# A change to a kernel

A Trainium2 kernel in Tile. Each change is traced through the code before it is run; then its result is given, and at the end why.

## The inputs

From the reference program:

~~~python
D_MODEL = 1024
BATCH = 1
SEQ = 512
DEPTH = 1
DEC_BATCH = 8
DEC_SEQ = 4
PAST_LEN = 4096
PAGE_SIZE = 128
D_RNN = D_MODEL
N_LRU_BLOCKS = 8
LRU_BLOCK = D_RNN // N_LRU_BLOCKS
CONV_LRU = 4
LRU_C = 8.0
N_HEADS = 8
N_KV = 2
HEAD_DIM = D_MODEL // N_HEADS
WINDOW = 128
N_BUCKETS = 32
MAX_EXACT = N_BUCKETS // 2
MAX_DISTANCE = 128
D_FF = 4 * D_MODEL
CONV_FF = 3
EPS = 1e-6
Q_COLS = N_HEADS * HEAD_DIM
KV_COLS = N_KV * HEAD_DIM
IN_COLS = D_RNN + Q_COLS + 2 * KV_COLS + 2 * D_MODEL
kernel_name = "hawk_swa_sink_convffn_step"
_drawn_inputs = setup_inputs
def setup_inputs(seed: int = 0) -> dict:
    key = jax.random.key(seed)
    ks = jax.random.split(key, 32)
    nrm = lambda k, shape, s: s * jax.random.normal(k, shape, jnp.float32)
    u = jax.random.uniform(ks[20], (DEPTH, D_RNN), jnp.float32, 0.9, 0.999)
    sa = u ** (1.0 / LRU_C)
    return {
        "x_prompt": nrm(ks[0], (BATCH, SEQ, D_MODEL), 1.0),
        "x_sample": nrm(ks[1], (DEC_BATCH, DEC_SEQ, D_MODEL), 1.0),
        "state_lru_h": nrm(ks[2], (DEPTH, DEC_BATCH, D_RNN), 0.5),
        "state_lru_conv": nrm(ks[3], (DEPTH, DEC_BATCH, CONV_LRU - 1, D_RNN), 1.0),
        "cache_win_k": nrm(ks[4], (DEPTH, DEC_BATCH, WINDOW, N_KV, HEAD_DIM), 1.0),
        "cache_win_v": nrm(ks[5], (DEPTH, DEC_BATCH, WINDOW, N_KV, HEAD_DIM), 1.0),
        "state_ffn_conv": nrm(ks[6], (DEPTH, DEC_BATCH, CONV_FF - 1, 2 * D_FF), 1.0),
        "norm_mix_pre": 1.0 + nrm(ks[7], (DEPTH, D_MODEL), 0.05),
        "norm_mix_post": 1.0 + nrm(ks[8], (DEPTH, D_MODEL), 0.05),
        "norm_ffn_pre": 1.0 + nrm(ks[9], (DEPTH, D_MODEL), 0.05),
        "norm_ffn_post": 1.0 + nrm(ks[10], (DEPTH, D_MODEL), 0.05),
        "w_in": nrm(ks[11], (DEPTH, D_MODEL, IN_COLS), D_MODEL ** -0.5),
        "conv_lru_w": nrm(ks[12], (DEPTH, CONV_LRU, D_RNN), CONV_LRU ** -0.5),
        "conv_lru_b": nrm(ks[13], (DEPTH, D_RNN), 0.01),
        "lru_wr": nrm(ks[14], (DEPTH, N_LRU_BLOCKS, LRU_BLOCK, LRU_BLOCK), LRU_BLOCK ** -0.5),
        "lru_br": nrm(ks[15], (DEPTH, D_RNN), 0.1),
        "lru_wi": nrm(ks[16], (DEPTH, N_LRU_BLOCKS, LRU_BLOCK, LRU_BLOCK), LRU_BLOCK ** -0.5),
        "lru_bi": nrm(ks[17], (DEPTH, D_RNN), 0.1),
        "lru_lambda": jnp.log(sa) - jnp.log1p(-sa),
        "w_lru_o": nrm(ks[18], (DEPTH, D_RNN, D_MODEL), D_RNN ** -0.5),
        "w_attn_o": nrm(ks[19], (DEPTH, Q_COLS, D_MODEL), Q_COLS ** -0.5),
        "w_out": nrm(ks[21], (DEPTH, D_MODEL, D_MODEL), D_MODEL ** -0.5),
        "attn_sink": nrm(ks[22], (DEPTH, N_HEADS), 1.0),
        "rel_bias": nrm(ks[23], (N_BUCKETS, N_HEADS), 0.5),
        "w_up": nrm(ks[24], (DEPTH, D_MODEL, 2 * D_FF), D_MODEL ** -0.5),
        "ffn_conv_w": nrm(ks[25], (DEPTH, CONV_FF, 2 * D_FF), CONV_FF ** -0.5),
        "ffn_conv_b": nrm(ks[26], (DEPTH, 2 * D_FF), 0.01),
        "w_down": nrm(ks[27], (DEPTH, D_FF, D_MODEL), D_FF ** -0.5),
    }
def setup_inputs(seed=0):
    import zlib
    import numpy as np
    out = dict(_drawn_inputs(seed))
    spreads = {}
    factors = {'ffn_conv_b': 6.958}
    for name, (base, spread) in spreads.items():
        noise = np.random.default_rng([zlib.crc32(name.encode()), seed]).standard_normal(out[name].shape)
        drawn = base * np.exp(spread * noise) if base else spread * noise
        out[name] = __import__('jax').numpy.asarray(drawn.astype(out[name].dtype))
    for name, factor in factors.items():
        out[name] = (out[name] * factor).astype(out[name].dtype)
    return out
~~~

## The kernel

This version passes the check below. Parts that the changes do not touch are left out, as marked.

~~~python
import math
from contextlib import ExitStack
import numpy as np
import concourse.bass as bass
import concourse.tile as tile
from concourse import mybir
from concourse.masks import make_identity
from concourse._compat import with_exitstack
F32 = mybir.dt.float32
F32R = mybir.dt.float32r
AF = mybir.ActivationFunctionType
ALU = mybir.AluOpType
AX = mybir.AxisListType
P = 128
D = 1024
KD = D // P
SEQ = 512
DB = 8
DT = 4
NS = DB * DT
NT = SEQ + NS
HALF = ((0, 256), (256, NT))
HALF2 = ((0, 272), (272, NT))
HN = 272
BP = SEQ - HN
# ... lines 26 to 31 left out
FLAT = SEQ + 7 * DB
FLATU = SEQ + 6 * DB
NEG = -1.0e30
EPS = 1e-6
SCALE = HD ** -0.5
SKEY = 2 * WIN + NKV * NS
S_BUFS = 53
W_BUFS = 12
# ... lines 40 to 45 stand in the diff
LOADS = 10
E_BUFS = 5
RG_APART = 0
APART = ()
DN_BUFS = 2
SUMS = (4, 3)
# ... lines 52 to 57 left out
EARLY = 4
PLAIN = 6
FB = (1.0,)
LASTS = 6
HELD = 5
TY = 1
# ... lines 64 to 70 stand in the diff
KEEP = 3
FILL = 1
TURNED = 8
GATES = (51, 53, 55, 57, 72, 73, 74, 75)
EXPS = (60, 61, 62, 63, 78, 79, 80, 81)
SCANS = (64, 65, 67, 69, 82, 83, 85, 86)
# ... lines 77 to 81 left out
def _shape_constants():
# ... lines 83 to 87 left out
    for tq in range(DT):
        for kv in range(NKV):
# ... lines 90 to 95 left out
            for b in range(DB):
                for tk in range(DT):
                    dd = tq - tk
                    if 0 <= dd < WIN:
                        col = 2 * WIN + kv * NS + b * DT + tk
# ... lines 101 to 105 left out
    return {
# ... lines 107 to 109 left out
        "c_hsel": np.ascontiguousarray(hsel.reshape(NH, P).T),
    }
@with_exitstack
def hawk_step(ctx, tc, I, O):
    nc = tc.nc
    act, dve, pool, pe = nc.scalar, nc.vector, nc.gpsimd, nc.tensor
    keep = ctx.enter_context(tc.tile_pool(name="const", bufs=1))
    sp = ctx.enter_context(tc.tile_pool(name="slots", bufs=S_BUFS))
    wp = ctx.enter_context(tc.tile_pool(name="wsplit", bufs=W_BUFS))
    tp = ctx.enter_context(tc.tile_pool(name="temps", bufs=T_BUFS))
# ... lines 120 to 122 left out
    psx = ctx.enter_context(tc.tile_pool(name="psx", bufs=5, space=bass.MemoryType.PSUM))
    drp = ctx.enter_context(tc.tile_pool(name="scratch", bufs=1, space=bass.MemoryType.DRAM))
    ctx.enter_context(tc.manual_schedule(engines={pe.engine}))
    mixer = ExitStack()
    cp = mixer.enter_context(tc.tile_pool(name="mixer_const", bufs=1))
    mixer.enter_context(tc.manual_schedule(engines={act.engine, dve.engine, pool.engine}))
# ... lines 129 to 135 stand in the diff
        return psm.tile([P, 512], F32, tag="mm", name=name)
    def PX(name):
        return psx.tile([P, 512], F32, tag="aux", name=name)
    def SM(name, shape, tag="sm"):
        return smp.tile(shape, F32, tag=tag, name=name)
    def f32(ap):
        return ap.bitcast(F32)
    def mm(out, l, r, start, stop):
        pe.matmul(out, l, r, start=start, stop=stop)
    def sub(out, a, b):
        dve.tensor_tensor(out=out, in0=a, in1=b, op=ALU.subtract)
    def mul(out, a, b):
        dve.tensor_tensor(out=out, in0=a, in1=b, op=ALU.mult)
    def add(out, a, b):
        dve.tensor_tensor(out=out, in0=a, in1=b, op=ALU.add)
    def stt(out, a, s_, b, op0, op1):
        dve.scalar_tensor_tensor(out=out, in0=a, scalar=s_, in1=b, op0=op0, op1=op1)
    side, now, serial, late, last, mids, after, taps = [], [0], [0], [], [], [], [], []
    def start_at(t, gen):
        serial[0] += 1
        side.append([t, serial[0], gen])
# ... lines 157 to 162 left out
    def tick(target=0, dt=1):
# ... lines 164 to 166 left out
        split = [wsplit_hi(u) for u in wclaim(target)]
# ... lines 168 to 177 left out
        for f in last:
            f()
        last.clear()
# ... lines 181 to 185 left out
    ident = keep.tile([P, P], F32, name="ident")
    make_identity(nc, ident)
# ... lines 188 to 206 left out
    in_slots = {("out", c) for c in range(3, 8)} | {("in", c) for c in qkv_order[3:FIRST]}
    wraw, wunits, wnext = {}, {}, [0]
    def wname(i):
        return "_".join(str(z) for z in order[i])
    def wload(i):
        key = order[i]
        raw = wraw[i] = rp.tile([P, KD, P], F32, tag="raw", name="raw_" + wname(i))
        if key[0] == "wg":
            for z, nme in enumerate(("lru_wr", "lru_wi")):
                nc.sync.dma_start(out=raw[:, 4 * z:4 * z + 4, :],
                                  in_=I[nme][0, 4 * key[1]:4 * key[1] + 4].rearrange("n c d -> c n d"))
        else:
            nc.sync.dma_start(out=raw, in_=wsrc(key))
    def wclaim(target):
        target = min(target, 2 * len(order))
        for i in range(len(wraw), min(len(order), (target + 1) // 2 + 2)):
            if target:
                wload(i)
        got = list(range(wnext[0], target))
        wnext[0] = max(wnext[0], target)
        return got
    def wsplit_hi(un, eng=None):
        i, u = un // 2, un % 2
        hl = []
        for x in "hl":
            if order[i] in in_slots:
                t_ = S(f"w{x}{u}_{wname(i)}", F32R)[:, 0:512]
                t_ = t_.rearrange("p (k n) -> p k n", k=4)
            else:
                t_ = wp.tile([P, 4, P], F32R, tag="w", name=f"w{x}{u}_{wname(i)}")
            hl.append(t_)
        raw = wraw[i][:, 4 * u:4 * u + 4, :]
        if eng is None:
            act.activation(hl[0], raw, AF.Copy)
# ... lines 241 to 244 left out
    def wsplit_lo(raw, hl, eng=None):
        (eng or dve).tensor_tensor(out=hl[1], in0=raw, in1=f32(hl[0]), op=ALU.subtract)
    def upto(key, a, look):
        return 2 * (wpos[key] + look) + a + 1
    class Full:
        def __init__(self, name, half=HALF):
            self.name, self.half, self.t = name, half, {}
        def alloc(self, k):
            new = S if k or self.name not in APART else (lambda nm, dt: cp.tile([P, SLOT], dt, name=nm))
            self.t[k] = (new(f"{self.name}H{k}", F32R), new(f"{self.name}L{k}", F32R))
            return self.t[k]
        def get(self, k, a, j):
            lo, hi = self.half[a]
            return self.t[k][j][:, lo:hi]
    class Pairs:
# ... lines 260 to 262 left out
        def get(self, k, a, j):
            if (k // 2, a) not in self.t:
                self.t[k // 2, a] = [S(f"{self.name}{x}{k // 2}_{a}", F32R) for x in "HL"]
            return self.t[k // 2, a][j][:, (k % 2) * HN:(k % 2 + 1) * HN]
    def mmhalf_low_last(ps, key, X, a):
        wh, wl = ([wunits[2 * wpos[key] + k // 4][j][:, k % 4, :] for k in range(KD)] for j in range(2))
        n = X.half[a][1] - X.half[a][0]
        for k in range(KD):
            mm(ps[:, :n], wh[k], X.get(k, a, 0), k == 0, False)
            mm(ps[:, :n], wh[k], X.get(k, a, 1), False, False)
# ... lines 273 to 275 left out
        for k in range(KD):
            mm(ps[:, :n], wl[k], X.get(k, a, 0), False, k == KD - 1)
    def mmhalf(ps, key, X, a, ks=range(KD)):
        n = X.half[a][1] - X.half[a][0]
        for k in ks:
            wh, wl = (wunits[2 * wpos[key] + k // 4][j][:, k % 4, :] for j in range(2))
            xh, xl = X.get(k, a, 0), X.get(k, a, 1)
            mm(ps[:, :n], wh, xh, k == 0, False)
            mm(ps[:, :n], wh, xl, False, False)
            mm(ps[:, :n], wl, xh, False, k == KD - 1)
    def step(key, X, a, done, target=None, look=2, quick=False):
        first_ = key == order[0] and a == 0
        ps = first_ps if first_ else PM("pm" + "_".join(str(z) for z in key) + f"_{a}")
        if first_:
            pass
        elif quick:
            mmhalf(ps, key, X, a, range(4))
            now[0] += 0.5
            sides()
            mmhalf(ps, key, X, a, range(4, 8))
            done(a, ps)
        elif len(wunits) <= 2 * FIRST and a == 0 and key in order[1:FIRST]:
            mmhalf_low_last(ps, key, X, a)
        else:
            mmhalf(ps, key, X, a)
        tick(upto(key, a, look) if target is None else target, 0.5 if quick else 1)
        if first_:
            after.append(lambda: mids.insert(1, lambda: done(a, ps)))
        elif not quick:
            (last if len(wunits) <= 2 * FIRST and a == 0 else late).append(lambda: done(a, ps))
    xp = I["x_prompt"][0]
    xs = I["x_sample"].rearrange("b t d -> (b t) d")
    TOK = [(i * P, P, xp[i * P:(i + 1) * P, :]) for i in range(4)] + [(SEQ, NS, xs)]
    rows_a = cp.tile([96, P], F32, name="rows_a")
# ... lines 310 to 316 stand in the diff
            xt[i, z] = S(f"x{i}_{z}")
            nc.sync.dma_start(out=xt[i, z][:n, 0:512], in_=src[:, 512 * z:512 * z + 512])
    raw0 = wraw[0] = rp.tile([P, KD, P], F32, tag="raw", name="raw_" + wname(0))
    for z in range(2):
        xload(0, (z,))
        xload(1, (z,))
        nc.sync.dma_start(out=raw0[:, 4 * z:4 * z + 4, :], in_=wsrc(order[0])[:, 4 * z:4 * z + 4, :])
    wload(1)
    wload(2)
    relx = cp.tile([P, NH], F32, name="relx")
    pool.memset(relx, 0.0)
    nc.sync.dma_start(out=relx[:NBK, :], in_=I["rel_bias"])
    ohp = T("ohp")[:, 0:WIN]
# ... lines 330 to 338 stand in the diff
    pw = PM("ps_warm")
    ps0 = PX("ps_rows_a0")
    def dummy(z):
        mm(pw[:, (z % 4) * P:(z % 4 + 1) * P], ones, ones, True, True)
    for z in range(WARM):
        dummy(z)
    pe.transpose(ps0[:, 0:8], rows_a[0:8, :], ident[0:8, 0:8])
    for z in range(KEEP):
        dummy(z)
    G_PRE, G_POST, G_FPRE, G_FPOST, C_W, C_B, C_BR, C_BI, C_LAM = 0, 8, 16, 24, 32, 64, 72, 80, 88
    def newton_rstd(r, v, s_, sq):
        act.activation(s_, sq, AF.Sqrt, scale=1.0 / D, bias=epst)
        dve.tensor_scalar(v, sq, 1.0 / D, EPS, ALU.mult, ALU.add)
        dve.reciprocal(r, s_)
        mul(s_, r, r)
        stt(s_, s_, -0.5, v, ALU.mult, ALU.mult)
        stt(r, s_, 1.5, r, ALU.add, ALU.mult)
    h = Full("h")
    for k in range(KD):
# ... lines 358 to 360 left out
    def xsquare(i, z, on_act):
        n = TOK[i][1]
        j_, x_, o_ = T(f"jk{i}_{z}")[:n, 0:512], xt[i, z][:n, 0:512], ss[:n, z, i:i + 1]
        if on_act:
            act.activation(j_, x_, AF.Square, accum_out=o_)
        else:
            dve.scalar_tensor_tensor(out=j_, in0=x_, scalar=1.0, in1=x_, op0=ALU.mult, op1=ALU.mult, accum_out=o_)
    def xsquares(i):
        xsquare(i, 0, True)
        xsquare(i, 1, False)
    def xrstd(lo, hi):
        c = slice(lo, hi)
        add(ss[:, 0, c], ss[:, 0, c], ss[:, 1, c])
        newton_rstd(ss[:, 1, c], ss[:, 3, c], ss[:, 2, c], ss[:, 0, c])
# ... lines 375 to 384 stand in the diff
    u0, u1 = wclaim(2)
    first_ps = PM("pm_first")
    def first_mm(k, i0, i1, start=False, stop=False):
        mm(first_ps[:, :256], wunits[k // 4][i0][:, k % 4, :], h.get(k, 0, i1), start, stop)
    ps_ta = []
    def turn_a(z):
        for k in range(4 * z, 4 * z + 4):
            if not z:
                ps_ta.append(PX(f"ps_ta{k}"))
            for q in range(2):
                pe.transpose(turned_a(k)[:, q * P:(q + 1) * P], xtile(q, k), ident)
    def turned_a(k):
        return ps_ta[k % 4][:, k // 4 * 256:k // 4 * 256 + 256]
    def first_low(z):
        for k in range(4 * z, 4 * z + 4):
            first_mm(k, 1, 0, stop=k == KD - 1)
# ... lines 401 to 403 left out
    for z in range(2):
        for k in range(4 * z, 4 * z + 4):
            hsplit(k, 0, turned_a(k))
# ... lines 407 to 412 left out
                first_mm(k - 1, 0, 1)
        if z == 0:
            turn_a(1)
            for k in range(4):
                first_mm(k, 0, 1)
            first_low(0)
# ... lines 419 to 447 stand in the diff
        t0 = TOK[i0][0]
        spans = [(TOK[i][0] - t0, TOK[i][1], i) for i in range(i0, i1)]
        n = spans[-1][0] + spans[-1][1]
        last.append(lambda: xrstd(i0, i1))
        for o, w, i in spans:
            last.append(lambda o=o, w=w, i=i: dve.tensor_scalar(dg[:, o:o + w], ident[:, :w], ss[:, 1, i:i + 1], None,
                                                                ALU.mult))
        yield
        def spread_roots():
            ps = PX(f"ps_rep{i0}")
            mm(ps[:, 0:n], ones, dg[:, 0:n], True, True)
            if not i0:
                mm(ps[:NH, 256:256 + WIN], relx, ohp, True, True)
                ps_ohp.append(ps)
            act.copy(rep[:, t0:t0 + n], ps[:, 0:n])
        if i0:
            spread_roots()
        else:
            mids.insert(0, spread_roots)
    def norms():
# ... lines 468 to 482 stand in the diff
    nc.sync.dma_start(out=rows_b[0:32, :], in_=I["conv_lru_w"].rearrange("o t (k p) -> (o t k) p", p=P))
    for r, nme in ((32, "conv_lru_b"), (40, "lru_br"), (48, "lru_bi"), (56, "lru_lambda")):
        nc.sync.dma_start(out=rows_b[r:r + 8, :], in_=I[nme].rearrange("o (k p) -> (o k) p", p=P))
    fv = keep.tile([P, 256], F32, name="fv")
    rows_f = cp.tile([P, 2, P], F32, name="rows_f")
# ... lines 488 to 496 left out
    strow = drp.tile([32, D], F32, name="strow")
    nc.sync.dma_start(out=strow[0:24, :], in_=I["state_lru_conv"][0].rearrange("b i d -> (b i) d"))
    nc.sync.dma_start(out=strow[24:32, :], in_=I["state_lru_h"][0])
    st_b = S("st_b")
    stT = cp.tile([P, KD, 32], F32, name="stT")
    def state_blocks():
        src = strow.rearrange("r (k a c) -> a r k c", a=4, c=32)
        for a in range(4):
            nc.sync.dma_start(out=st_b[32 * a:32 * a + 32, 0:256].rearrange("p (k c) -> p k c", k=KD), in_=src[a])
# ... lines 506 to 508 left out
    def params():
        ps = PX("ps_rows")
        pe.transpose(ps[:, 0:96], rows_a[:, :], ident[:96, :96])
        for z in range(2):
            pe.transpose(ps[:, (z + 1) * P:(z + 2) * P], rows_f[:, z, :], ident)
# ... lines 514 to 519 left out
        act.activation(la, la, AF.Exp, scale=-1.0)
# ... lines 521 to 523 left out
        pmul = lambda o, x, y: pool.tensor_tensor(out=o, in0=x, in1=y, op=ALU.mult)
        pmul(lz, lz, la)
        pmul(lz2, lz, lz)
        pool.tensor_scalar(cc, lz2, 1.0 / 17.0, 1.0 / 15.0, ALU.mult, ALU.add)
# ... lines 528 to 531 left out
        pool.tensor_scalar(la, lam, -1.0, 0.0, ALU.mult, ALU.max)
        pool.tensor_scalar(cc, cc, 2.0, None, ALU.mult)
        pool.tensor_tensor(out=cc, in0=cc, in1=la, op=ALU.add)
        pool.tensor_scalar(cneg, cc, -8.0, None, ALU.mult)
        pool.tensor_scalar(cc, cc, 8.0, None, ALU.mult)
# ... lines 537 to 548 left out
    rscr = drp.tile([NH, 3 * WIN], F32, name="rscr")
    rrep = [drp.tile([P, 6 * WIN], F32, name=f"rrep{hp}") for hp in range(4)]
    btab = {}
    rvec = T("rvec")[:NH, 0:3 * WIN]
    def attn_tables():
        pool.memset(rvec, NEG)
        yield
        mids.append(lambda: dve.tensor_copy(rvec[:, WIN:2 * WIN], ps_ohp[0][:NH, 256:256 + WIN]))
        mids.append(lambda: pool.dma_start(out=rscr, in_=rvec))
        yield
    def sample_tables():
# ... lines 560 to 562 left out
        ohs = T("ohs")[:, 0:SKEY]
        nc.sync.dma_start(out=ohs, in_=I["c_ohs"])
        mk = []
        for g in range(2):
            m_ = T(f"mk{g}")[:, 0:SKEY]
            nc.sync.dma_start(out=m_, in_=I["c_msk"][g])
            mk.append(m_)
        yield 2
        ps = PX("ps_bs")
        mm(ps[:, 0:SKEY], lt.rearrange("p b h t -> p (b h t)"), ohs, True, True)
        yield
        dve.scalar_tensor_tensor(out=hsel, in0=sinkb, scalar=1.0, in1=hsel, op0=ALU.mult, op1=ALU.mult, accum_out=sinkr)
# ... lines 575 to 577 left out
    def load_rep(hp):
        r = rscr[2 * hp:2 * hp + 2, :]
        pool.dma_start(out=rrep[hp], in_=bass.AP(r.tensor, r.offset, [[0, P], [1, 6 * WIN]]))
    def load_btab(hp):
        bt = S(f"btab{hp}")[:, 0:512].rearrange("p (h j) -> p h j", h=2)
        src = rrep[hp][:, :]
        a = bass.AP(src.tensor, src.offset + WIN - 1, [[6 * WIN - 1, P], [3 * WIN, 2], [1, 2 * WIN]])
        pool.dma_start(out=bt, in_=a)
        btab[hp] = bt
    def cache_shift():
        for src, dst in (("cache_win_k", "s_win_k"), ("cache_win_v", "s_win_v")):
            act.dma_start(out=O[dst][0, :, 0:WIN - DT, :, :].rearrange("b j k d -> b (j k d)"),
                           in_=I[src][0, :, DT:WIN, :, :].rearrange("b j k d -> b (j k d)"))
        yield
    qs = cp.tile([P, DB, NH, DT], F32, name="qs")
    kn = cp.tile([P, NKV, NS], F32, name="kn")
    vn = cp.tile([P, NKV, NS], F32, name="vn")
    Q, K, V, A = Full("q"), Full("k"), Full("v"), Full("a")
    def split_ps(X, k, a, ps, extra=()):
        n = HALF[a][1] - HALF[a][0]
        act.activation(X.get(k, a, 0), ps[:, :n], AF.Copy)
        for dst, src in extra:
            act.copy(dst, src)
        sub(X.get(k, a, 1), ps[:, :n], f32(X.get(k, a, 0)))
    def scaled(dst, ps, a):
        lo, hi = HALF[a]
        mul(dst, ps[:, :hi - lo], rep[:, lo:hi])
# ... lines 605 to 610 left out
    def k_out(kv, kt):
        px = PX(f"pk{kv}")
        pe.transpose(px[:, 0:P], kt, ident)
# ... lines 614 to 618 left out
    def k_done(kv, a, ps):
        t = T(f"ks{kv}_{a}")
        scaled(t[:, 0:HALF[a][1] - HALF[a][0]], ps, a)
        if a == 0:
            K.alloc(kv)
            last.append(lambda: split_ps(K, kv, a, t))
        else:
            kt = SM(f"klast{kv}", [P, P])
            last.append(lambda: split_ps(K, kv, a, t, [(kn[:, kv, :], t[:, 256:288]), (kt, t[:, 128:256])]))
            start_at(now[0] + 2, k_out(kv, kt))
    vtmp = {}
    def v_tok(kv, v):
        px = PX(f"pv{kv}")
        for n in range(4):
            pe.transpose(px[:, n * P:(n + 1) * P], v[:, n * P:(n + 1) * P], ident)
        yield
        vh, vl = V.alloc(kv)
        act.activation(vh[:, 0:512], px, AF.Copy)
# ... lines 637 to 641 left out
    def v_done(kv, a, ps):
        lo, hi = HALF[a]
        if a == 0:
            vtmp[kv] = T(f"v{kv}")
        v = vtmp[kv]
        scaled(v[:, lo:hi], ps, a)
        if a == 1:
            act.copy(vn[:, kv, :], v[:, SEQ:NT])
            start_at(now[0] + 1, v_tok(kv, v))
    def softmax_a(s3, nh, sink, nm):
# ... lines 652 to 655 left out
        dve.tensor_scalar(ng, mx, -1.0, None, ALU.mult)
# ... lines 657 to 661 left out
    def softmax_b(s3, nh, sm, ex):
        add(sm, sm, ex)
        dve.reciprocal(sm, sm)
        for j in range(nh):
            dve.tensor_scalar(s3[:, j, :], s3[:, j, :], sm[:, j:j + 1], None, ALU.mult)
    def scale_qs():
        r = rep[:, SEQ:NT].rearrange("p (b t) -> p b t", b=DB)
# ... lines 669 to 673 left out
    def attn_unit(hp, n):
        kv, np_ = hp // 2, n // 2
# ... lines 676 to 679 left out
        ps = PX(f"psc{hp}_{n}")
        for j in range(2):
            qh, ql = (Q.t[2 * hp + j][z][:, n * P:(n + 1) * P] for z in range(2))
# ... lines 683 to 687 left out
        s = T(f"s{hp}_{n}")
        s3 = s[:, 0:2 * w].rearrange("p (h j) -> p h j", h=2)
        stt(s3, ps[:, 0:2 * w].rearrange("p (h j) -> p h j", h=2), rq[:, n:n + 1], btab[hp][:, :, 2 * WIN - w:2 * WIN],
            ALU.mult, ALU.add)
        se = softmax_a(s3, 2, sinkb[:, 2 * hp:2 * hp + 2], f"{hp}_{n}")
# ... lines 693 to 695 left out
        blocks = tq.tile([P, 512], F32, tag="q", name=f"pb{hp}_{n}")[:, 0:2 * w]
        dve.transpose(blocks.rearrange("p (b x q) -> p b x q", b=4, q=32),
                      s[:, 0:2 * w].rearrange("p (x b k) -> p b x k", b=4, k=32))
        rows = drp.tile([P, 2 * w], F32, name=f"pd{hp}_{n}")
        nc.sync.dma_start(out=rows, in_=blocks)
        yield
        pt = tq.tile([P, 512], F32, tag="q", name=f"pt{hp}_{n}")[:, 0:2 * w]
        src = rows.rearrange("(a k) (b x) -> b k a x", a=4, b=4)
        for b in range(4):
            nc.sync.dma_start(out=pt[32 * b:32 * b + 32].rearrange("p (a x) -> p a x", a=4), in_=src[b])
        yield 3
        tH, tL = T(f"tH{hp}_{n}", F32R), T(f"tL{hp}_{n}", F32R)
        act.activation(tH[:, 0:2 * w], pt, AF.Copy)
        sub(tL[:, 0:2 * w], pt, f32(tH[:, 0:2 * w]))
        yield
        if n % 2 == 0:
            pvps[hp] = PX(f"pvp{hp}_{np_}")
        pvp = pvps[hp]
# ... lines 714 to 720 left out
        if n % 2 == 1:
            yield
            parts_ = []
            for j in range(2):
                hd = 2 * hp + j
                if np_ == 0:
                    A.alloc(hd)
                src = pvp.rearrange("p (y h q) -> p y h q", h=2, q=32)[:, :, j, :]
                oh, ol = (A.get(hd, 0, z) if np_ == 0 else A.t[hd][z][:, 256:512] for z in range(2))
                oh, ol = (x.rearrange("p (y q) -> p y q", q=32) for x in (oh, ol))
                act.activation(oh, src, AF.Copy)
                parts_.append((ol, src, oh))
            for ol, src, oh in parts_:
                sub(ol, src, f32(oh))
    vnt = cp.tile([NKV * NS, HD], F32, name="vnt")
    pso = [None]
    def sample_rows():
        px = PX("pkn")
        pe.transpose(px[:64, 0:P], kn.rearrange("p k n -> p (k n)"), ident)
        pe.transpose(px[:64, P:2 * P], vn.rearrange("p k n -> p (k n)"), ident)
        yield
        knt = SM("knt", [NKV * NS, HD])
        dve.tensor_copy(knt, px[:64, 0:P])
        dve.tensor_copy(vnt, px[:64, P:2 * P])
        for t_, dst in ((knt, "s_win_k"), (vnt, "s_win_v")):
            for kv in range(NKV):
                pool.dma_start(out=O[dst][0, :, WIN - DT:WIN, kv, :], in_=t_[kv * NS:(kv + 1) * NS, :])
        yield
    def sample_attn(g):
        kcT = []
        kb = RAW(f"cache_win_k{g}")
        src = I["cache_win_k"][0, 4 * g:4 * g + 4].rearrange("b (e j) k (a d) -> a k j (b e) d", e=4, a=4)
        for kv in range(NKV):
            for a in range(4):
                nc.sync.dma_start(out=kb[32 * a:32 * a + 32, 512 * kv:512 * kv + 512].rearrange("p (x d) -> p x d", d=32),
                                  in_=src[a, kv])
# ... lines 757 to 760 left out
        for half in range(2):
            kt = S(f"kcT{g}{half}")
            dve.transpose(kt[:, 0:512].rearrange("p (b k x) -> p k b x", b=2, k=NKV), kb4[:, :, 2 * half:2 * half + 2, :])
            kcT.append(kt)
        yield
        ps = PX(f"pss{g}")
# ... lines 767 to 769 left out
            mm(ps[32 * b:32 * b + 32, 0:2 * WIN], qs[:, 4 * g + b, :, :].rearrange("p h t -> p (h t)"),
               kcT[b // 2][:, (b % 2) * 256:(b % 2) * 256 + 256], True, True)
        yield
        s = T(f"ss{g}")
        stt(s[:, 0:SKEY], ps[:, 0:SKEY], SCALE, biasS[:, g, :], ALU.mult, ALU.add)
        s3 = s[:, 0:SKEY].rearrange("p (o j) -> p o j", o=1)
# ... lines 776 to 782 stand in the diff
        pe.transpose(px[:64, 2 * P:3 * P], s[:, 2 * P:SKEY], ident)
        yield
        pt = T(f"spt{g}")
        dve.tensor_copy(pt[:, 0:2 * P], px[:, 0:2 * P])
        dve.tensor_copy(pt[:64, 2 * P:3 * P], px[:64, 2 * P:3 * P])
        yield
        po = PX(f"pso{g}")
# ... lines 790 to 795 left out
        so = T(f"so{g}")[:, 0:HD]
        dve.tensor_copy(so, po[:, 0:HD])
        yield
        px = PX(f"psot{g}")
        pe.transpose(px[:, 0:P], so, ident)
        yield
        ov = px[:, 0:P].rearrange("p (b h t) -> p b h t", b=4, h=NH)
        parts_ = [[A.t[hd][z][:, SEQ + 16 * g:SEQ + 16 * g + 16].rearrange("p (b t) -> p b t", b=4) for z in range(2)]
                  for hd in range(NH)]
        for hd, (oh, ol) in enumerate(parts_):
            act.activation(oh, ov[:, :, hd, :], AF.Copy)
# ... lines 807 to 809 left out
    stage = cp.tile([P, KD, 64], F32, name="stage")
# ... lines 811 to 813 left out
    def xr_done(c, a, ps):
        if a == 0:
            xr = xrt[c] = T(f"xr{c}")
            pool.memset(xr[:, 0:3], 0.0)
            pool.tensor_copy(xr[:, SEQ + 3:SEQ + 3 + 7 * DB].rearrange("p (b i) -> p b i", b=DB)[:, :, 0:3],
# ... lines 819 to 822 left out
        smpv = xr[:, SEQ + 3:SEQ + 3 + 7 * DB].rearrange("p (b i) -> p b i", b=DB)
        mul(xr[:, 259:515], ps[:, 0:256], rep[:, 256:512])
        mul(smpv[:, :, 3:7], ps[:, 256:288].rearrange("p (b t) -> p b t", b=DB),
            rep[:, SEQ:NT].rearrange("p (b t) -> p b t", b=DB))
        xc[c] = S(f"xc{c}")
        act.activation(xc[c][:, 0:FLAT], xr[:, 0:FLAT], AF.Identity, bias=pv[:, C_B + c:C_B + c + 1],
                       scale=pv[:, C_W + c:C_W + c + 1])
        taps.extend(lambda t=t: xr_tap(c, t) for t in range(1, 4))
    def xr_tap(c, t):
        xr = xrt[c]
        wv = pv[:, C_W + 8 * t + c:C_W + 8 * t + c + 1]
        stt(xc[c][:, 0:FLAT], xr[:, t:t + FLAT], wv, xc[c][:, 0:FLAT], ALU.mult, ALU.add)
        if t < 3:
            return
        smpv = xr[:, SEQ + 3:SEQ + 3 + 7 * DB].rearrange("p (b i) -> p b i", b=DB)
        pool.tensor_copy(stage[:, c, 0:3], xr[:, SEQ:SEQ + 3])
        pool.tensor_copy(stage[:, c, 3:27].rearrange("p (b i) -> p b i", b=DB), smpv[:, :, 4:7])
    def gates(c):
        xH, xL = T(f"xcH{c}", F32R), T(f"xcL{c}", F32R)
        act.activation(xH[:, 0:FLAT], xc[c][:, 0:FLAT], AF.Copy)
        sub(xL[:, 0:FLAT], xc[c][:, 0:FLAT], f32(xH[:, 0:FLAT]))
        rg[c] = cp.tile([P, SLOT], F32, name=f"rg{c}") if c < RG_APART else S(f"rg{c}")
        yield
        pss = []
        for z in range(2):
            wh, wl = (wunits[2 * wpos["wg", c // 4] + z][j][:, c % 4, :] for j in range(2))
            for a in range(2):
                f0 = slice(a * (FLAT // 2), (a + 1) * (FLAT // 2))
                ps = PX(f"pg{z}{a}_{c}")
                o = ps[:, :FLAT // 2]
# ... lines 853 to 855 left out
                pss.append(ps)
        yield
        ig = T(f"ig{c}")
        for z, bcol, dst in ((0, C_BR, rg[c]), (1, C_BI, ig)):
            for a in range(2):
                f0 = slice(a * (FLAT // 2), (a + 1) * (FLAT // 2))
                act.activation(dst[:, f0], pss[2 * z + a][:, :FLAT // 2], AF.Sigmoid, bias=pv[:, bcol + c:bcol + c + 1])
        yield
        mul(xc[c][:, 0:FLAT], ig[:, 0:FLAT], xc[c][:, 0:FLAT])
    def lru_exp(c):
        r = rg[c][:, 0:FLAT]
        t1 = lt_t[c] = T(f"lt{c}")[:, 0:FLAT]
        act.activation(r_t := T(f"th{c}")[:, 0:FLAT], r, AF.Tanh, scale=cc[:, c:c + 1])
        act.activation(r, r, AF.Exp, scale=cneg[:, c:c + 1])
        a2 = t1
        pool.tensor_tensor(out=a2, in0=r, in1=r, op=ALU.mult)
        yield
        stt(t1, a2, 1.0, r_t, ALU.add, ALU.mult)
        dve.tensor_scalar(t1, t1, 0.0, None, ALU.max)
        pool.memset(t1[:, 0:1], 1.0)
    def lru_scan(c):
        r, t1, ix = rg[c], lt_t[c], xc[c]
        act.activation(t1, t1, AF.Sqrt)
        pool.tensor_tensor(out=ix[:, 0:FLAT], in0=ix[:, 0:FLAT], in1=t1, op=ALU.mult)
        sep = slice(SEQ + 2, FLAT, 7)
# ... lines 881 to 883 left out
        hs = T(f"hs{c}")
        dve.tensor_tensor_scan(hs[:, 0:FLAT], r[:, 0:FLAT], ix[:, 0:FLAT], 0.0, ALU.mult, ALU.add)
        yield
        hv = hs[:, SEQ + 3:SEQ + 3 + 7 * DB].rearrange("p (b i) -> p b i", b=DB)
        lh, ll = L.alloc(c)
        oh, ol = (x[:, SEQ:NT].rearrange("p (b t) -> p b t", b=DB) for x in (lh, ll))
        act.activation(lh[:, 0:SEQ], hs[:, 0:SEQ], AF.Copy)
        act.activation(oh, hv[:, :, 0:4], AF.Copy)
        sub(ll[:, 0:SEQ], hs[:, 0:SEQ], f32(lh[:, 0:SEQ]))
        sub(ol, hv[:, :, 0:4], f32(oh))
        pool.tensor_copy(stage[:, c, 27:28], hs[:, SEQ - 1:SEQ])
        pool.tensor_copy(stage[:, c, 32:40], hv[:, :, 3])
    def lru_states():
        o_t = rp.tile([P, KD, 2, 32], F32, tag="raw", name="lru_rows")
# ... lines 898 to 902 left out
            d_ = O[dst][0] if dst.endswith("h") else O[dst][0].rearrange("b i d -> (b i) d")
            d_ = d_.rearrange("r (c a d) -> a r c d", a=4, d=32)
            for a in range(4):
                nc.sync.dma_start(out=d_[a], in_=o_t[32 * a + r0:32 * a + r0 + n, :, g, :])
            yield
    def once(f, *args):
# ... lines 909 to 922 stand in the diff
    start_at(19, sample_rows())
    start_at(SAMPLE[0] - 4, scale_qs())
    for g in range(2):
        start_at(SAMPLE[g] - 3, sample_attn(g))
    for c in range(8):
        start_at(GATES[c], gates(c))
        start_at(EXPS[c], lru_exp(c))
        start_at(SCANS[c], lru_scan(c))
    handlers = {16: (k_done, 0), 17: (k_done, 1), 18: (v_done, 0), 19: (v_done, 1)}
    for hd in range(NH):
        handlers[8 + hd] = (q_done, hd)
    def in_done(c):
        f, z = handlers[c]
        return lambda a, ps: f(z, a, ps)
# ... lines 937 to 943 stand in the diff
    sg, gl = {}, {}
    def gate_done(dst, c, name, raw):
        def f(a, ps):
            lo, hi = HALF[a]
            if a == 0:
                dst[c] = S(f"{name}{c}")
            scaled(dst[c][:, lo:hi], ps, a)
            if a == 1 and not raw:
                start_at(now[0] + 1, once(gate_later, dst, c))
        return f
    def gate_later(dst, c):
        act.activation(dst[c][:, 0:NT], dst[c][:, 0:NT], AF.Sigmoid)
    for c in range(8):
        for a in range(2):
            step(("in", 28 + c), h, a, gate_done(sg, c, "ga", True), look=1 if now[0] + 1 >= GATES[0] else 2)
        start_at(GATES[0] + c + 1, once(gate_later, sg, c))
        for a in range(2):
            step(("in", c), h, a, lambda a, ps, c=c: xr_done(c, a, ps), look=1 if now[0] + 1 >= GATES[0] else 2)
    def ao_done(c):
        def f(a, ps):
            lo, hi = HALF[a]
            mul(sg[c][:, lo:hi], sg[c][:, lo:hi], ps[:, :hi - lo])
        return f
    for c in range(8):
        for a in range(2):
            step(("ao", c), A, a, ao_done(c), look=1 if now[0] + 1 <= GATES[3] + 2 else 2)
    for c in range(8):
        raw = 75 + 2 * c > GATES[7] + 1 and c < 7
        for a in range(2):
            step(("in", 20 + c), h, a, gate_done(gl, c, "gl", raw), look=1 if now[0] + 1 <= GATES[7] + 2 else 2)
        if raw:
            start_at(SCANS[7] + c - 1, once(gate_later, gl, c))
    start_at(now[0] + 8, lru_states())
# ... lines 977 to 983 stand in the diff
    def lo_done(c):
        def f(a, ps):
            lo, hi = HALF2[a]
            g = gl[c][:, lo:hi]
            mul(g, g, ps[:, :hi - lo])
            pool.tensor_tensor(out=g, in0=g, in1=sg[c][:, lo:hi], op=ALU.add)
            def split_m():
                act.activation(M.get(c, a, 0), g, AF.Copy)
                sub(M.get(c, a, 1), g, f32(M.get(c, a, 0)))
            late.append(split_m)
        return f
    for c, a in [(c, a) for c in range(6) for a in range(2)] + [(6, 0), (7, 0), (6, 1), (7, 1)]:
        step(("lo", c), L, a, lo_done(c), target=upto(("lo", min(c, 6) if a == 0 else c), a, 2))
    act.activation(warm, epst, AF.Sqrt)
    mixer.close()
    def stats(acc, nch, nm, more=None):
        ps = PX("pst_" + nm)
# ... lines 1001 to 1008 left out
    def diag(r, n, nm):
        dg = T("dg_" + nm)
        for z in range((n + P - 1) // P):
            w = min(P, n - z * P)
            dve.tensor_scalar(dg[:, z * P:z * P + w], ident[:, :w], r[:, z:z + 1], None, ALU.mult)
        return dg
    def spread(dg, n, nm):
        rep = PX("rep_" + nm)
        mm(rep[:, :n], ones, dg[:, :n], True, True)
        return rep
    def sq_sum(acc, src, n, first, nm):
        if first:
            act.activation(acc[:, :n], src, AF.Square)
            if n % P:
                pool.memset(acc[:, n:n + P - n % P], 0.0)
        else:
            sq = T("sq_" + nm)
            act.activation(sq[:, :n], src, AF.Square)
# ... lines 1027 to 1041 left out
    def operand(nm, k, j):
        if (nm, k // 2) not in B:
            B[nm, k // 2] = [S(f"{nm}{x}{k // 2}", F32R) for x in "HL"]
# ... lines 1045 to 1048 left out
    h2f, mt = {}, [S(f"mt{c}") for c in range(8)]
    x1d = drp.tile([KD, P, NT], F32, name="x1d")
    def h2_half0(c):
        if c // 2 not in h2f:
            h2f[c // 2] = S(f"h2f{c // 2}")
        return h2f[c // 2][:, (c % 2) * HN:(c % 2 + 1) * HN]
    def norm_chain(a, acc):
        lo, hi = HALF2[a]
        n = hi - lo
# ... lines 1058 to 1063 left out
        with tc.high_priority(offset=HP):
            rep = spread(dg, n, f"m{a}")
            acc2 = T(f"accx{a}")
            sq = {}
            def x1_(c):
                return x1[c][:, lo:hi]
            for c in range(0 if a else 8):
                m_ = mt[c][:, lo:hi]
                stt(m_, m_, pv[:, G_POST + c:G_POST + c + 1], rep[:, :n], ALU.mult, ALU.mult)
                pool.tensor_tensor(out=x1_(c), in0=x1_(c), in1=m_, op=ALU.add)
                sq_sum(acc2, x1_(c), n, c == 0, f"x{a}_{c}")
            for g in range(6 if a else 0):
                for c in range(2 * g, 2 * g + 2) if g < 4 else ():
                    m_ = mt[c][:, lo:hi]
                    stt(m_, m_, pv[:, G_POST + c:G_POST + c + 1], rep[:, :n], ALU.mult, ALU.mult)
                    pool.tensor_tensor(out=x1_(c), in0=x1_(c), in1=m_, op=ALU.add)
                for c in range(2 * g - 3, 2 * g - 1) if 1 <= g < 6 else ():
                    if 0 <= c < 8:
                        sq[c] = acc2 if c == 0 else T(f"sq_x{a}_{c}")
# ... lines 1083 to 1094 left out
        with tc.high_priority(offset=HP):
            rep = spread(dg, n, f"f{a}")
            def normed(c, dst):
                stt(dst, x1[c][:, lo:hi], pv[:, G_FPRE + c:G_FPRE + c + 1], rep[:, :n], ALU.mult, ALU.mult)
            def first(k2):
                return h2f[k2][:, 0:2 * HN]
            if a == 0:
                for k2 in range(5):
                    if k2 < 4:
                        for c in (2 * k2, 2 * k2 + 1):
                            normed(c, h2_half0(c))
                        act.activation(operand2(("b11", "b21")[k2 // 2], k2 % 2, 0), first(k2), AF.Copy)
# ... lines 1107 to 1113 left out
            def high(nm, src):
                for k in range(2):
                    act.activation(operand2(nm, k, 0), src(k), AF.Copy)
            def low(nm, src):
                for k in range(2):
                    sub(operand2(nm, k, 1), src(k), f32(operand2(nm, k, 0)))
            for k2 in range(5):
                if k2 < 4:
# ... lines 1122 to 1124 left out
                    act.activation(operand2(("b12", "b22")[k2 // 2], k2 % 2, 0), n2[k2], AF.Copy)
# ... lines 1126 to 1130 left out
            for c in range(8):
                nc.sync.dma_start(out=x1d[c], in_=x1[c][:, 0:NT])
            t2 = [T(f"t2_{k}")[:, 0:2 * HN] for k in range(2)]
            for k in range(2):
                sub(first(k), first(k), second(k))
                stt(t2[k], first(k), -1.0, second(2 + k), ALU.mult, ALU.subtract)
# ... lines 1137 to 1148 left out
            for nm, src in (("t3", second), ("t1", first), ("t4", lambda k: first(2 + k))):
                high(nm, src)
                yield TY
                low(nm, src)
                yield TY
    def out_done(c, acc):
        def f(a, ps):
            lo, hi = HALF2[a]
            n = hi - lo
            act.activation(mt[c][:, lo:hi], ps[:, :n], AF.Copy)
            sq_sum(acc, mt[c][:, lo:hi], n, c == 0, f"wo{a}_{c}")
        return f
    sfT = fp.tile([P, 4, KD, 16, 2], F32, name="sfT")
    stage_p = fp.tile([P, KD, 2, 8], F32, name="stage_p")
    def sf_groups(g0, g1):
        return sfT[:, g0:g1].rearrange("p g c r m -> p (g c r m)")
    def ffn_prev():
        src = I["state_ffn_conv"].rearrange("o b i (m n) -> (o b i m) n", n=D)
        src = src.rearrange("(r g) (c a d) -> a r (g c) d", g=4, a=4, d=32)
        rows = [S(f"sf_rows{kk}")[:, 0:512] for kk in range(2)]
        for kk in range(2):
            for a in range(4):
                nc.sync.dma_start(out=rows[kk][32 * a:32 * a + 32].rearrange("p (x d) -> p x d", d=32),
                                  in_=src[a][:, 16 * kk:16 * kk + 16])
# ... lines 1173 to 1183 left out
    for p_ in range(EARLY, 32):
# ... lines 1185 to 1187 left out
        else:
            todo_ = [("s", p_, nm) for nm in (XOF if p_ < 31 else ENDS)]
            places = [x for x in todo_ if x[2] in LAST_PLACES.get(p_, ("a12", "p3", "p1", "a22"))]
        for x in todo_:
            plan.append(x)
            ready[p_] = len(plan) + CHAIN + 3
            due += x in places
            while due and halves_ and len(plan) >= ready.get(CH * halves_[0][1] + CH - 1, len(plan) + 1):
                plan.append(halves_.pop(0))
# ... lines 1197 to 1205 left out
    def needs(key):
# ... lines 1207 to 1212 left out
        _, p_, nm = key
# ... lines 1214 to 1217 left out
    def load(key):
        if key in raws:
            return
        nm = "raw_" + "_".join(str(z) for z in key)
        if key[0] == "dn":
            _, q, c = key
            if q == QL - 1 and c >= DNS:
                raws[key] = raw = S(nm)[:, 0:CH * P].rearrange("p (k n) -> p k n", k=CH)
            else:
                raws[key] = raw = pd.tile([P, CH, P], F32, tag="d", name=nm)
            src = w_dn[q * CH * P:(q + 1) * CH * P, c * P:(c + 1) * P]
        elif key == ("up", 31, "s"):
            raws[key] = [S(f"{nm}{z}")[:, 0:512].rearrange("p (k n) -> p k n", k=4) for z in range(2)]
# ... lines 1231 to 1233 left out
        else:
            raws[key] = raw = rp.tile([P, KD, P], F32, tag="raw", name=nm)
# ... lines 1236 to 1239 left out
            src = w_up[:, key[1] * P:(key[1] + 1) * P]
        nc.sync.dma_start(out=raw, in_=src.rearrange("(k p) n -> p k n", p=P))
    def source(key):
# ... lines 1243 to 1248 left out
        _, p_, nm = key
# ... lines 1250 to 1264 left out
    def do_high(key):
        src, hl = source(key), []
        for x in "hl":
            nm = f"w{x}_" + "_".join(str(z) for z in key)
            if key[0] == "dl" or key[0] == "e" and units.index(key) >= W_BUFS // 2:
                t_ = S(nm, F32R)[:, 0:512].rearrange("p (k n) -> p k n", k=4)
            else:
                t_ = wp.tile([P, 4, P], F32R, tag="w", name=nm)
            hl.append(t_)
        act.activation(hl[0], src, AF.Copy)
        usplit[key] = (hl, src)
    def do_low(key):
        hl, src = usplit[key]
# ... lines 1278 to 1308 left out
    def product(ps, ws, nm, start, stop):
        for k in range(4):
            wh, wl = (ws[j][:, k, :] for j in range(2))
            xh, xl = operand(nm, k, 0), operand(nm, k, 1)
# ... lines 1313 to 1341 left out
    F = Full("f")
# ... lines 1343 to 1404 left out
        ps, e = pst.setdefault(p_, {}), e_.setdefault(p_, {})
# ... lines 1406 to 1447 left out
    def down(q, c, a, done):
        lo, hi = HALF[a]
        wide[0] += wide[0] > 0
        ps = (PX if wide[0] % 2 else PM)(f"pmdn_{q}_{c}_{a}")
        for k in range(CH):
            wh, wl = (usplit["dl", k, c // 4][j][:, c % 4, :] if q == QL else usplit["dn", q, c][j][:, k, :]
                      for j in range(2))
            xh, xl = (F.get(q * CH + k, a, j) for j in range(2))
# ... lines 1456 to 1459 left out
    def down_done(q, c):
        def f(a, ps):
            lo, hi = HALF[a]
# ... lines 1463 to 1485 left out
    def ffn_states(g0, g1):
# ... lines 1487 to 1489 left out
        o1 = S(f"ffn_rows_s{g0}")
# ... lines 1491 to 1521 left out
    for i, x in enumerate(plan):
# ... lines 1523 to 1530 left out
        else:
            _, q, c, a = x
# ... lines 1533 to 1540 left out
    yp, ys = O["y_p"][0], O["y_s"].rearrange("b t d -> (b t) d")
    sq7 = {}
    def finish_b(acc):
        lo, hi = HALF[1]
# ... lines 1545 to 1554 left out
    def rows_t(i, between=None):
        t0, nn, _ = TOK[i]
# ... lines 1557 to 1568 left out
    def last_done(c, acc):
        def f(a, ps):
            lo, hi = HALF[a]
# ... lines 1572 to 1589 left out
        ps = PM(f"ptok{i}_{kk}")
# ... lines 1591 to 1616 left out
        ps = PM(f"pend{z}")
# ... lines 1618 to 1652 left out
    for _, q, c, a in held:
# ... lines 1654 to 1656 left out
        ps = tokens(i, kk)
# ... lines 1658 to 1703 left out
def kernel(**inputs):
# ... lines 1705 to 1708 left out
    for name in _INS:
        a = np.ascontiguousarray(inputs[name])
        arrays[f"in_{name}_dram"] = a
        I[name] = nc.dram_tensor(f"in_{name}_dram", a.shape, mybir.dt.from_np(a.dtype), kind="ExternalInput").ap()
    for name, a in _shape_constants().items():
        arrays[f"in_{name}_dram"] = a
        I[name] = nc.dram_tensor(f"in_{name}_dram", a.shape, mybir.dt.from_np(a.dtype), kind="ExternalInput").ap()
    for i, (name, shape) in enumerate(_OUTS):
        O[name] = nc.dram_tensor(f"out_{i}_dram", shape, F32, kind="ExternalOutput").ap()
# ... lines 1718 to 1721 left out
~~~

## The check

Each version is built for the chip and then run in the instruction-level simulator with its race detector on. The run must end, and the outputs must be finite and agree with the reference within bounds. A version can fail by a data race, a semaphore race, a deadlock, NaN or inf, wrong values, a read of memory that it has not written, or a refusal by the build. The simulator fills memory that was never written with NaN and refuses most reads of bytes that still belong to an earlier tile. Tile gives a tile its slot at its first write; tiles of one tag take their slots in the order in which the code first writes them, while other ready work may be reordered; a deadlock over slots is found when the kernel is built.

## Change 1, to the kernel above

~~~diff
--- before.py
+++ after.py
@@ -40,6 +40,7 @@
 T_BUFS = 10
 RAW_BUFS = 5
 SLOT = 568
+TSLOT = 576
 CH = 4
 CHAIN = 10
 AHEAD = 4
@@ -64,7 +65,7 @@
 TX = 4
 DNS = 5
 LAST_PLACES = {29: ('p3', 'p1', 'a22'), 30: ('p3', 'p1', 'a22'), 31: ('p1', 'a22')}
-FIRST = 5
+FIRST = 6
 ATTN = (8, 10, 12, 14, 16, 18, 20, 22, 24, 26, 29, 32, 35, 38, 40, 42)
 SAMPLE = (41, 46)
 WARM = 5
@@ -129,7 +130,7 @@
     def S(name, dt=F32):
         return sp.tile([P, SLOT], dt, tag="s", name=name)
     def T(name, dt=F32):
-        return tp.tile([P, FLAT + 4], dt, tag="t", name=name)
+        return tp.tile([P, TSLOT], dt, tag="t", name=name)
     def RAW(name):
         return rp.tile([P, D], F32, tag="raw", name=name)
     def PM(name):
@@ -310,7 +311,17 @@
     act.dma_start(out=rows_a[0:8, :], in_=I["norm_mix_pre"].rearrange("o (k p) -> (o k) p", p=P))
     warm = keep.tile([P, 1], F32, name="warm")
     act.activation(warm, epst, AF.Sqrt)
-    xt = {}
+    xt, xl = {}, {}
+    def xblocks(yp):
+        xl[yp] = S(f"xl{yp}")
+        src = xp[2 * P:4 * P, :].rearrange("(t w y) (k b f) -> b w t (y k) f", w=4, y=2, k=KD, b=4)
+        for b in range(4):
+            nc.sync.dma_start(out=xl[yp][32 * b:32 * b + 32, 0:512].rearrange("p (x f) -> p x f", f=32), in_=src[b, yp])
+    def xblocks_sample():
+        xl[4] = S("xl4")
+        src = xs.rearrange("t (k b f) -> b t k f", b=4, f=32)
+        for b in range(4):
+            nc.sync.dma_start(out=xl[4][32 * b:32 * b + 32, 0:256].rearrange("p (k f) -> p k f", f=32), in_=src[b])
     def xload(i, halves=(0, 1)):
         t0, n, src = TOK[i]
         for z in halves:
@@ -330,9 +341,15 @@
     pool.memset(ohp, 0.0)
     nc.sync.dma_start(out=ohp[:NBK, :], in_=I["c_ohp"])
     wload(3)
+    xblocks(0)
+    xblocks(1)
+    wload(4)
+    xblocks_sample()
+    wload(5)
+    xblocks(2)
+    xblocks(3)
     for i in (2, 3, 4):
         xload(i)
-    wload(4)
     for r, nme in ((8, "norm_mix_post"), (16, "norm_ffn_pre"), (24, "norm_ffn_post")):
         nc.sync.dma_start(out=rows_a[r:r + 8, :], in_=I[nme].rearrange("o (k p) -> (o k) p", p=P))
     pv = keep.tile([P, 96], F32, name="pv")
@@ -375,10 +392,14 @@
     def xtile(i, k):
         n = TOK[i][1]
         return xt[i, k // 4][:n, (k % 4) * P:(k % 4 + 1) * P]
-    def hsplit(k, a, ps):
+    def hsplit(k, a, src, z=0):
         g = pv[:, G_PRE + k:G_PRE + k + 1]
-        act.activation(h.get(k, a, 0), ps, AF.Copy, scale=g)
-        stt(h.get(k, a, 1), ps, g, f32(h.get(k, a, 0)), ALU.mult, ALU.subtract)
+        hi, lo = (h.get(k, a, j) for j in range(2))
+        spans = [((256 * z, 256 * z + 256), (0, 256)), ((512 + 32 * z, 544 + 32 * z), (256, 288))] if a else [((0, 256), (0, 256))]
+        for (i0, i1), (o0, o1) in spans:
+            act.activation(hi[:, o0:o1], src[:, i0:i1], AF.Copy, scale=g)
+        for (i0, i1), (o0, o1) in spans:
+            stt(lo[:, o0:o1], src[:, i0:i1], g, f32(hi[:, o0:o1]), ALU.mult, ALU.subtract)
     xsquare(0, 0, True)
     xsquare(1, 0, False)
     act.copy(pv[:, 0:8], ps0[:, 0:8])
@@ -419,29 +440,31 @@
     first_mm(7, 0, 1)
     first_low(1)
     xsquare(1, 1, False)
-    xn = [S(f"xn{k}") for k in range(KD)]
-    xdram = drp.tile([KD, P, NT], F32, name="xdram")
-    tb = []
-    def keep_a(k):
-        act.copy(xn[k][:, 0:256], turned_a(k))
-    def keep_b(k, ps):
-        (dve.tensor_copy if k % 4 > 1 else act.copy)(xn[k][:, 256:NT], ps[:, :288])
+    xn, xb = [S(f"xn{z}") for z in range(4)], {}
+    xdram = drp.tile([4, P, 512], F32, name="xdram")
+    xdramb = drp.tile([4, P, 576], F32, name="xdramb")
+    def keep_a(z):
+        act.copy(xn[z][:, 0:512], ps_ta[z])
     def put_away():
-        for k in range(KD):
-            pool.dma_start(out=xdram[k], in_=xn[k][:, 0:NT])
+        for kp in range(4):
+            pool.dma_start(out=xdramb[kp], in_=xb[kp])
+        yield 4
+        for z in range(4):
+            pool.dma_start(out=xdram[z], in_=xn[z][:, 0:512])
             yield
     rep = cp.tile([P, NT], F32, name="rep")
     rq = cp.tile([P, 4], F32, name="rq")
-    def turn_b(ks):
-        tb.extend(PX(f"ps_tb{k}") for k in ks)
-        for group in ((2, 3), (4,)):
-            for k in ks:
-                for i in group:
-                    t0, n, _ = TOK[i]
-                    pe.transpose(tb[k][:, t0 - 256:t0 - 256 + n], xtile(i, k), ident[:n, :n])
-        for k in ks:
-            last.append(lambda k=k, ps=tb[k]: hsplit(k, 1, ps[:, :288]))
-        last.extend(lambda k=k, ps=tb[k]: keep_b(k, ps) for k in ks)
+    def turn_b(yp):
+        for kp in range(4):
+            if not yp:
+                xb[kp] = T(f"xb{kp}")
+            o = xb[kp][:, 0:512].rearrange("p (k t w y) -> p w y k t", k=2, w=4, y=2)[:, yp]
+            dve.transpose(o, xl[yp][:, 0:512].rearrange("p (y w k t) -> p w y k t", y=2, w=4, k=2)[:, kp])
+    def turn_sample():
+        for kp in range(4):
+            dve.transpose(xb[kp][:, 512:576], xl[4][:, 64 * kp:64 * kp + 64])
+    def split_b(k):
+        hsplit(k, 1, xb[k // 2], k % 2)
     ps_ohp = []
     def roots(i0, i1):
         dg = T(f"dg_{i0}")
@@ -468,15 +491,15 @@
         xsquare(0, 1, True)
         yield from roots(0, 2)
         yield
-        last.extend(lambda k=k: keep_a(k) for k in (0, 4, 1, 5, 2, 6))
-        last.append(lambda: xsquares(2))
-        yield
-        turn_b(range(4))
-        last.extend(lambda k=k: keep_a(k) for k in (3, 7))
-        yield
-        turn_b(range(4, KD))
-        last.extend(lambda i=i: xsquares(i) for i in (3, 4))
-        yield
+        last.extend(lambda z=z: keep_a(z) for z in range(4))
+        yield
+        last.extend(lambda yp=yp: turn_b(yp) for yp in range(2))
+        yield
+        last.extend(lambda yp=yp: turn_b(yp) for yp in range(2, 4))
+        last.append(turn_sample)
+        last.extend(lambda k=k: split_b(k) for k in range(KD))
+        yield
+        last.extend(lambda i=i: xsquares(i) for i in (2, 3, 4))
         yield from roots(2, 5)
         dve.tensor_scalar(rq, ss[:, 1, 0:4], SCALE, None, ALU.mult)
     rows_b = rows_a[32:96, :]
@@ -776,7 +799,7 @@
         se = softmax_a(s3, 1, sinkr, f"smp{g}")
         yield
         softmax_b(s3, 1, *se)
-        yield
+        yield 2
         px = PX(f"pst{g}")
         pe.transpose(px[:, 0:P], s[:, 0:P], ident)
         pe.transpose(px[:, P:2 * P], s[:, P:2 * P], ident)
@@ -909,14 +932,14 @@
         f(*args)
         yield
     start_at(1, norms())
-    start_at(13, put_away())
+    start_at(8, put_away())
     start_at(1, attn_tables())
     start_at(14, state_blocks())
     start_at(9, params())
     start_at(78, cache_shift())
     for hp in range(4):
-        start_at((3, 5, 11, 18)[hp], once(load_rep, hp))
-        start_at((4, 8, 15, 24)[hp], once(load_btab, hp))
+        start_at((5, 7, 11, 18)[hp], once(load_rep, hp))
+        start_at((7, 10, 15, 24)[hp], once(load_btab, hp))
     start_at(12, sample_tables())
     for u, (hp, n) in enumerate((hp, n) for hp in range(4) for n in range(4)):
         start_at(ATTN[u], attn_unit(hp, n))
@@ -937,7 +960,7 @@
     for z, c in enumerate(qkv_order[:FIRST]):
         step(("in", c), h, 0, in_done(c), target=2 * z + 4 if z + 2 <= FIRST else 2 * FIRST)
     for z, c in enumerate(qkv_order[:FIRST]):
-        step(("in", c), h, 1, in_done(c), target=2 * FIRST + (0, 2, 4, 6, 6)[z])
+        step(("in", c), h, 1, in_done(c), target=2 * FIRST + (0, 2, 4, 6, 6, 6)[z])
     for c in qkv_order[FIRST:]:
         for a in range(2):
             step(("in", c), h, a, in_done(c))
@@ -977,7 +1000,9 @@
     x1 = [S(f"x1_{k}") for k in range(KD)]
     def x_again():
         for k in range(KD):
-            nc.sync.dma_start(out=x1[k][:, 0:NT], in_=xdram[k])
+            nc.sync.dma_start(out=x1[k][:, 0:256], in_=xdram[k % 4][:, k // 4 * 256:k // 4 * 256 + 256])
+            for lo, hi, z in ((256, SEQ, 256 * (k % 2)), (SEQ, NT, 512 + NS * (k % 2))):
+                nc.sync.dma_start(out=x1[k][:, lo:hi], in_=xdramb[k // 2][:, z:z + hi - lo])
         yield
     start_at(now[0] + 3, x_again())
     M = Pairs("m")
~~~

### Trace

1. The diff in order.
- `TSLOT = 576` becomes the width of the "t" tag; it was `FLAT + 4` = 572.
- `FIRST` goes from 5 to 6: one more qkv key gets its low half early, and its four split weights use tag "s".
- `xblocks` and `xblocks_sample` fill `xl[0..4]` (tag "s") by sync DMA. `wload(5)` joins the early loads.
- `hsplit` takes a source plus `z`, and splits into spans.
- `xn` shrinks from 8 to 4 "s" tiles. DRAM becomes `xdram` [4,P,512] plus `xdramb` [4,P,576].
- `turn_b` changes from PE transposes in PSUM to DVE transposes into `xb` (tag "t"). `norms` is re-staged.
- Sample attention gains one tick.
- `put_away` moves to 8; `load_rep` and `load_btab` times move.
- The a=1 target tuple gets a sixth entry. `x_again` reads the new layout.

2. Does `xblocks` place the right elements? Token = 256 + 8t + 2w + y, and `src[b, yp]` fixes w = yp. So `xl[yp][32b+t, (8y+k)*32+f]` = x[256+8t+2yp+y, 128k+32b+f]. The group `(y k)` has strides 1024 and 128 with 8 k's, so it merges into one dim of 16. Four DMAs cover all 128 partitions and columns 0:512.

3. `turn_b(yp)`, kp=0, yp=0: the input view `(y w k t)` with w=kp takes columns 256y+64kp+32k+t, that is x-index 8y+2kp+k, one 32-wide block per (y,k). The output view `(k t w y)` with w=yp writes column 256k+8t+2yp+y. Block transposition puts feature f on partition 32b+f, so `xb[kp][32b+f, 256k+token-256]` holds feature block 2kp+k. kp=3, yp=3 ends at column 256+248+6+1=511. Each side has three free dims of 2,2,32, which fits a 4-D operand, and both are fp32 SBUF. The strided output only changes addresses; blocks stay 32×32.

4. Sample: `xl[4][32b+t, 32k+f]` is transposed per 64 columns to `xb[kp][:, 512:576]`, giving 512+32(k%2)+t. `hsplit(k,1,xb[k//2],k%2)` reads 256z..256z+256 into 0:256 and 512+32z..544+32z into 256:288. `h.get(k,1,j)` is 256:544, 288 wide. The last column, 575, fits 576, whereas 572 would have been too narrow. For a=0 the single span is 0:256 of `turned_a(k)`.

5. Is anything read before it is written in program order? With `norms` at 1: tick 1 square and roots, 2 spread, 3 `keep_a`, 4 `turn_b(0,1)`, 5 `turn_b(2,3)`, `turn_sample`, `split_b`, 6 squares and `xrstd`, 7 spread and `rq`. Six a=0 steps carry ticks 1 to 6, and the first a=1 step comes after tick 6, so `h` is already split. `put_away` at 8 finds all four `xb` written over 0:576, then resumes at 12 for `xn`. A done of the first a=1 step is queued after tick 7, when `rep[:, 256:544]` is already traced.

6. Copies back: `ps_ta[z]` holds k=z in 0:256 and k=z+4 in 256:512, so `xdram[k % 4][:, k // 4 * 256...]` matches `keep_a`. The second half comes from column 256(k%2), the sample from 512+32(k%2). All 544 columns of `x1[k]` are filled, and these are DRAM pool tiles, whose dependencies Tile tracks. Their completion waits are needed, since the Trainium skill's DMA page says queues give no read-after-write order.

7. Raw slots: six early loads against `RAW_BUFS = 5`. Does raw 5 lock the build? It needs raw 0 back, released by the splits from `wclaim(2)`. Those depend on raw 0, and work ahead of them on ACT and DVE reads x0, x1 and `rows_a[0:8]`, all loaded before `wload(5)`. No data that the splits need is loaded behind raw 5. Later: target 8 loads none (6), 10 loads raw 6, 12 loads raw 7, each five behind a key already split.

8. Weight slots: keys 0..2 use 12 "w" tiles. Keys 3..5 use 12 "s" tiles. In a=1, z=0 adds none; z=1 adds two units (4 tiles) after key 0 is finished; z=3 reaches 18 units, keys 6..8. `upto` for key 6 gives 17 and 18, adding nothing; key 7 gives 19, after key 6 frees its tiles. The tuple has six entries for six z.

9. Could the 53 "s" slots deadlock? Through tick 5: x2..x4 6, `xl` 5, h 16, in-weights 12, `xn` 4, K at most 4: 47, or 51 even with x0 and x1 still held. With one K pair, not two, two Q pairs make 53. `xl` is freed by tick 5's transposes, x2..x4 by tick 6's squares. `btab0` at 7 comes after that. `xn` is now four tiles released by about tick 15, less than eight from tick 13 on.

10. "t" slots: `xb` holds four of ten from tick 4 to the DMA at tick 8. Beside them are at most v0, v1, `dg_2`, one `ks`, and jk tiles that die at once. The Pool queue ahead of `put_away` has rvec, rscr, rep and btab transfers, none needing a later tile. The q handler body is left out; no count is made for it.

11. PSUM: `ps_tb` tiles vanish. `ps_rep0` reuses `ps_rows_a0`, and `ps_rep2` follows `keep_a`. Pressure falls. Space: 16 bytes more per "t" tile, 160 in total, at most, per partition.

12. Timing of consumers: does one step's delay of a=1 pass an attention read? Units at 8 need `btab[0]`, now at 7, and `rq` at 7. The unit at 12 needs q and k half 1; k or q at index j ends at step 6+j, applied at tick 8+j. Index 4 would meet tick 12 itself. `qkv_order` and the order inside `tick` are left out, so this stays open without a fault shown. V is wanted only after the DMA pair and `yield 3`, near 15. `btab1` at 10 precedes 16.

13. Sample delay: g=1 begins at 43, its scores at 46; then 47, 48, 50, 51, 52 and on put the A write near 55, subject to left-out lines. The ao steps begin at step 56.

14. Names: `mmhalf` and `product` bind their own `xl`; the later `yp` at function level is only shadowed by parameters.

15. Forecast: no fault follows from the printed lines. The riskiest new access is the strided DVE write into `xb`, closed by the index match in step 3 and the 576 width. The residual risk is a scheduling tick in hidden code. The version should pass.

Verdict before the run: it passes the check (chance of passing: 82 in 100).

### Result

The version passed the check.

## Why change 1 passed

A near version read memory that it had not written, or went out of bounds:

~~~text
RuntimeError: Attempt to read data for sbuf tensor rep_281 (id: 63) accessed memory that's uninitialized
~~~

From that version to this one:

~~~diff
--- before.py
+++ after.py
@@ -501,5 +501,4 @@
         yield
         last.extend(lambda i=i: xsquares(i) for i in (2, 3, 4))
-        yield
         yield from roots(2, 5)
         dve.tensor_scalar(rq, ss[:, 1, 0:4], SCALE, None, ALU.mult)
~~~

The place most easily broken is the first read of `rep[:, 256:544]`. With `norms` at 1, `xsquares` for 2, 3, 4 and the `xrstd` of `roots(2, 5)` are queued at tick 6. After the `yield` in `roots`, `spread_roots()` writes `rep[:, t0:t0 + n]` with t0 = 256 and n = 288 at tick 7. The seventh step, the first with a=1, appends its done to `late` after tick 7, so `scaled(...)` with `rep[:, lo:hi]` is traced later than that write.

The near version has one more `yield` between `last.extend(lambda i=i: xsquares(i) for i in (2, 3, 4))` and `yield from roots(2, 5)`. That moves the write to tick 8, where the done falls due. Its message names the sbuf tensor `rep`, uninitialized; the other tiles with such names, such as `rep_m0`, `rep_f0`, are PSUM. The reader is not named; likely it is the first a=1 done, run ahead of the generators in a `tick` body that is left out.

The rule comes from the code and the check's message: the read must stand after its write in traced order. In straight code like this, Tile by itself does not make a read wait for a write that is traced later.

On a chip. No chip run of this version is shown, and a pass in the simulator leaves that open.

The trace in hindsight. The forecast was right. Step 5 decided it: spread at tick 7, done queued after tick 7. It did not say that this leaves no spare tick; the near version shows that.
Step 12, "ends at step 6+j": six a=0 steps come first, so index j is step 7+j; its tick 8+j is right.
Step 13, "the ao steps begin at step 56": 24 qkv steps and 32 gate and xr steps precede, so the first is step 57.
Steps 10, 12 and 13 rested partly on left-out lines, and step 9 on an unseen `qkv_order`. The pass settles the doubt about slot deadlock, which is found when the kernel is built, and for the simulator the doubts about the index-4 meeting at tick 12 and the sample delay.

To carry over. When a change adds or removes a `yield` in a generator whose late stage writes a tile, count the tick of that write against the tick at which the first queued reader of those columns is traced.
